# A change to a kernel

A Trainium2 kernel in Tile. Each change is traced through the code before it is run; then its result is given, and at the end why.

## The inputs

From the reference program:

~~~python
D_MODEL = 1024
BATCH = 1
SEQ = 1024
DEPTH = 1
ATT_HEADS = 16
ATT_KV_HEADS = 2
ATT_HEAD_DIM = 64
ATT_WIDTH = ATT_HEADS * ATT_HEAD_DIM
KV_WIDTH = ATT_KV_HEADS * ATT_HEAD_DIM
WINDOW = 128
ATT_BLOCK = 128
REL_BUCKETS = 32
REL_MAX_DIST = 128
SG_GROUPS = 8
SG_CHUNK = 128
SG_WIDTH = 1024
SG_GROUP_DIM = SG_WIDTH // SG_GROUPS
SSM_WIDTH = 2 * D_MODEL
SSM_HEAD_DIM = 64
SSM_HEADS = SSM_WIDTH // SSM_HEAD_DIM
SSM_GROUPS = 4
SSM_STATE = 128
SSM_CONV = 4
SSM_CHUNK = 128
SSM_CONV_DIM = SSM_WIDTH + 2 * SSM_GROUPS * SSM_STATE
N_BRANCHES = 3
IN_SIZES = (ATT_WIDTH, KV_WIDTH, KV_WIDTH, ATT_WIDTH,
            SG_WIDTH, SG_WIDTH, SG_WIDTH,
            SSM_WIDTH, SSM_CONV_DIM, SSM_HEADS,
            N_BRANCHES * D_MODEL)
IN_COLS = sum(IN_SIZES)
EPS = 1e-6
kernel_name = "hybrid_swa_sgu_ssd_gated_merge"
_first_inputs = setup_inputs
_narrow_inputs = setup_inputs
~~~

The reference program's inputs, by name, type and shape:

~~~text
x: float32 [1, 1024, 1024]
w_in: float32 [1, 1024, 13600]
norm_pre: float32 [1, 1024]
norm_post: float32 [1, 1024]
rel_bias: float32 [32, 16]
att_sinks: float32 [1, 16]
sg_ln_g: float32 [1, 1024]
sg_ln_b: float32 [1, 1024]
sg_w: float32 [1, 8, 128, 128]
sg_b: float32 [1, 8, 128]
ssm_conv_w: float32 [1, 4, 3072]
ssm_conv_b: float32 [1, 3072]
ssm_dt_bias: float32 [1, 32]
ssm_a_log: float32 [1, 32]
ssm_d: float32 [1, 32]
ssm_norm_g: float32 [1, 2048]
w_br_att: float32 [1, 1024, 1024]
w_br_sg: float32 [1, 1024, 1024]
w_br_ssm: float32 [1, 2048, 1024]
w_out: float32 [1, 1024, 1024]
~~~

## The kernel

This version passes the check below. Parts that the changes do not touch are left out, as marked.

~~~python
import math
from contextlib import ExitStack
import numpy as np
import concourse.bass as bass
import concourse.tile as tile
from concourse import mybir
from concourse.masks import make_identity
from concourse._compat import with_exitstack
F32 = mybir.dt.float32
F32R = mybir.dt.float32r
AF = mybir.ActivationFunctionType
ALU = mybir.AluOpType
AX = mybir.AxisListType
PSUM = bass.MemoryType.PSUM
DRAM = bass.MemoryType.DRAM
P = 128
S = 1024
D = 1024
NB = S // P
# ... lines 20 to 25 stand in the diff
               ("zs", 1024), ("zm", 2048), ("x", 2048), ("B", 512), ("C", 512), ("dt", 32),
               ("gate", 3072)):
    OFF[_n] = _o
    _o += _w
@with_exitstack
def hybrid_kernel(ctx, tc, t, out):
    nc = tc.nc
    V, A, G, T = nc.vector, nc.scalar, nc.gpsimd, nc.tensor
    ctx.enter_context(tc.manual_schedule(engines={mybir.EngineType.PE}))
    const = ctx.enter_context(tc.tile_pool(name="const", bufs=1))
    dram = ctx.enter_context(tc.tile_pool(name="dram", bufs=1, space=DRAM))
    wp = ctx.enter_context(tc.tile_pool(name="wp", bufs=1))
    ps_mm = ctx.enter_context(tc.tile_pool(name="ps_mm", bufs=3, space=PSUM))
    ps_tr = ctx.enter_context(tc.tile_pool(name="ps_tr", bufs=2, space=PSUM))
    ps_ac = ctx.enter_context(tc.tile_pool(name="ps_ac", bufs=3, space=PSUM))
    def psum(pool, tag):
        return pool.tile([P, 512], F32, name="ps_" + tag, tag=tag)
    ident = const.tile([P, P], F32, name="ident")
    make_identity(nc, ident)
# ... lines 45 to 54 stand in the diff
    def rsqrt(dst, src, scale):
        V.tensor_scalar(dst, src, scale, EPS, op0=ALU.mult, op1=ALU.add)
        G.tensor_tensor(dst, dst, mhalf, op=ALU.pow)
    def load_w(src, pool=wp, bufs=3, eng=V):
        n = src.shape[-1]
        raw = pool.tile([P, n], F32, name="raw", tag="raw", bufs=bufs)
        nc.sync.dma_start(out=raw, in_=src)
        hi = pool.tile([P, n], F32R, name="whi", tag="whi", bufs=bufs)
        lo = pool.tile([P, n], F32R, name="wlo", tag="wlo", bufs=bufs)
        A.copy(hi, raw)
        eng.tensor_tensor(lo, raw, hi.bitcast(F32), op=ALU.subtract)
        return hi, lo
    def ct_unit(src, rhs, evac, cuts=(KT,)):
        def run(ws):
            whi, wlo = ws[0]
            acc = {}
            for k1, half in [(k1, half) for k1 in cuts for half in range(2)]:
                k0 = ([0] + list(cuts))[list(cuts).index(k1)]
                if k0 == 0:
                    acc[half] = psum(ps_mm, "mm")
                ps = acc[half]
                for kt in range(k0, k1):
                    ks = slice(kt * P, (kt + 1) * P)
                    T.matmul(ps, lhsT=whi[:, ks], rhs=rhs(0, kt, half), start=kt == 0, stop=False)
                    T.matmul(ps, lhsT=whi[:, ks], rhs=rhs(1, kt, half), start=False, stop=False)
                    T.matmul(ps, lhsT=wlo[:, ks], rhs=rhs(0, kt, half), start=False, stop=kt == KT - 1)
                if k1 == KT:
                    evac(half, ps)
                yield 5.2 * (k1 - k0) / KT
        return [src], run
    def tc_unit(srcs, lhs, evac, n, mid=None, lead=False):
        def run(ws):
            per = KT // len(ws)
            acc = {}
            plan = [(tt, 0, KT) for tt in range(NB)]
            if lead:
                plan = [(tt, 0, KT - 1) for tt in range(3)] + [(tt, KT - 1, KT) for tt in range(3)] + plan[3:]
            for tt, k0, k1 in plan:
                if k0 == 0:
                    acc[tt] = psum(ps_mm, "mm")
                o = acc[tt][:, :n]
                for kt in range(k0, k1):
                    if mid is not None and kt == KT // 2:
                        mid(tt)
                    whi, wlo = ws[kt // per]
                    ks = slice((kt % per) * n, (kt % per) * n + n)
                    T.matmul(o, lhsT=lhs(0, kt, tt), rhs=whi[:, ks], start=kt == 0, stop=False)
                    T.matmul(o, lhsT=lhs(1, kt, tt), rhs=whi[:, ks], start=False, stop=False)
                    T.matmul(o, lhsT=lhs(0, kt, tt), rhs=wlo[:, ks], start=False, stop=kt == KT - 1)
                if k1 == KT:
                    evac(tt, o)
                yield 2.6 * (k1 - k0) / KT
        return srcs, run
    class Stream:
        def __init__(self):
            self.units, self.loaded, self.cur, self.debt = [], None, None, 0.0
        def add(self, *units):
            self.units.extend(units)
        def _load(self):
            srcs, run = self.units.pop(0)
            return run([load_w(s) for s in srcs])
        def _step(self):
            while True:
                if self.cur is None:
                    if self.loaded is None:
                        if not self.units:
                            return None
                        self.loaded = self._load()
                    self.cur, self.loaded = self.loaded, None
                if self.loaded is None and self.units:
                    self.loaded = self._load()
                c = next(self.cur, None)
                if c is not None:
                    return c
                self.cur = None
        def fill(self, us):
            self.debt += us
            while self.debt > 1.3:
                c = self._step()
                if c is None:
                    self.debt = 0.0
                    return
                self.debt -= c
        def drain(self):
            while self._step() is not None:
# ... lines 140 to 145 stand in the diff
    hp = ph1.enter_context(tc.tile_pool(name="hp", bufs=1, side="right"))
    hT = [hp.tile([P, KT, S], F32R, name=f"hT{i}") for i in range(2)]
    def h_ct(part, kt, half):
        return hT[part][:, kt, half * 512:(half + 1) * 512]
    def h_tc(part, kt, tt):
        return hT[part][:, kt, tt * P:(tt + 1) * P]
    def gate_unit(i, pool):
        def evac(half, ps):
            gt = pool.tile([P, 512], F32, name="gt", bufs=2)
            A.activation(gt, ps, AF.Tanh, scale=0.5)
            nc.sync.dma_start(out=gate_dr[i, :, half * 512:(half + 1) * 512], in_=gt)
        return ct_unit(t["w_gate"][i], h_ct, evac)
    def silu2(dst, ps):
        A.activation(dst, ps, AF.Tanh, scale=0.5)
        V.scalar_tensor_tensor(dst, dst, 1.0, ps, op0=ALU.add, op1=ALU.mult)
    with ExitStack() as es:
        sc = es.enter_context(tc.tile_pool(name="sc", bufs=1))
        acs, etot, dth, edec = (sc.tile([P, NB, 32], F32, name=nm) for nm in ("acs", "etot", "dth", "edec"))
        dsk = sc.tile([P, 16], F32, name="dsk")
        ng = sc.tile([P, 16], F32, name="ng")
        ones = sc.tile([P, P], F32, name="ones")
        V.memset(ones, 1.0)
        ssum = const.tile([P, 32], F32, name="ssum")
        gmask = sc.tile([P, P], F32, name="gmask")
        wcv = sc.tile([P, 24, 4], F32, name="wcv")
        bcv = sc.tile([P, 128], F32, name="bcv")[:, 0:24]
        sp = es.enter_context(tc.tile_pool(name="sp", bufs=1))
        xg, bc, z2 = {}, {}, {}
        def z_unit(g, j):
            def evac(half, ps):
                if j == 0:
                    z2[g, half] = sp.tile([P, 4, 512], F32, name="z2", bufs=2)
                silu2(z2[g, half][:, j, :], ps)
# ... lines 179 to 185 stand in the diff
            def load_x(tt):
                xt = xp.tile([P, D], F32, name="xt", bufs=2)
                for i in range(1 if tt else 2):
                    f = slice(i * 512, (i + 1) * 512) if tt == 0 else slice(0, D)
                    nc.sync.dma_start(out=xt[:, f], in_=t["x"][tt * P:(tt + 1) * P, f])
                return xt
            def norm(tt, xt):
# ... lines 193 to 197 left out
                rs = xp.tile([P, 1], F32, name="rs", bufs=2)
# ... lines 199 to 205 left out
            def flip(tt, hh):
                for i in range(2):
# ... lines 208 to 211 left out
                    src = ps.rearrange("p (k s) -> p k s", k=4)
                    dst = [h[:, i * 4:(i + 1) * 4, tt * P:(tt + 1) * P] for h in hT]
# ... lines 214 to 221 left out
            with tc.manual_schedule(engines={mybir.EngineType.DVE, mybir.EngineType.Activation}):
# ... lines 223 to 226 left out
                flip(0, hh.pop(0))
                first_w(2)
                hh[1] = norm(1, xts.pop(1))
                first_w(3)
            def first_pre(tt):
                if tt + 2 < NB:
                    hh[tt + 2] = norm(tt + 2, load_x(tt + 2))
# ... lines 234 to 248 stand in the diff
            V.tensor_scalar(dsk, dsk, 0.5, None, op0=ALU.mult)
            V.tensor_scalar(ng, ng, 0.5, None, op0=ALU.mult)
            nc.sync.dma_start(out=wcv, in_=t["conv_w"])
            nc.sync.dma_start(out=bcv, in_=t["conv_b"])
            tri = xp.tile([P, P], F32, name="tri")
            V.memset(tri, 1.0)
            G.affine_select(tri, tri, pattern=[[1, P]], compare_op=ALU.is_ge, fill=0.0, base=0,
                            channel_multiplier=-1)
# ... lines 257 to 259 left out
            flat = lambda x: x.rearrange("p c h -> p (c h)")
# ... lines 261 to 269 left out
            s2 = xp.tile([P, n], F32, name="s2")
# ... lines 271 to 276 left out
            V.scalar_tensor_tensor(e, e, 2.0, ab, op0=ALU.mult, op1=ALU.add)
            dt3 = e.rearrange("p (c h) -> p c h", c=NB)
            aneg = xp.tile([P, 32], F32, name="aneg")
            A.activation(aneg, alog, AF.Exp)
            adt = xp.tile([P, NB, 32], F32, name="adt")
            V.scalar_tensor_tensor(adt, dt3, -1.0, aneg.unsqueeze(1).broadcast_to([P, NB, 32]),
                                   op0=ALU.mult, op1=ALU.mult)
            st.fill(10.4)
            ps = psum(ps_ac, "ac")
            T.matmul(ps[:, :n], lhsT=tri, rhs=flat(adt), start=True, stop=True)
            V.tensor_copy(flat(acs), ps[:, :n])
            ps = psum(ps_ac, "ac")
            T.matmul(ps[:, :n], lhsT=lowr, rhs=flat(adt), start=True, stop=True)
            A.activation(flat(edec), ps[:, :n], AF.Exp)
            V.tensor_scalar(flat(edec), flat(edec), 0.5, None, op0=ALU.mult)
            ps = psum(ps_ac, "ac")
            T.matmul(ps[:, :n], lhsT=ones, rhs=flat(adt), start=True, stop=True)
            A.activation(flat(etot), ps[:, :n], AF.Exp)
            V.tensor_scalar(flat(dth), e, 0.5, None, op0=ALU.mult)
            for i in range(2):
                ps = psum(ps_tr, "tr")
                T.transpose(ps[:, :P], flat(acs)[:, i * P:(i + 1) * P], ident)
                at = xp.tile([P, P], F32, name="at", bufs=2)
                A.copy(at, ps[:, :P])
                nc.sync.dma_start(out=acs_dr[i * P:(i + 1) * P, :], in_=at)
        mp = es.enter_context(tc.tile_pool(name="mp", bufs=1, reuse_waits="tile"))
        def conv_unit(g, j):
            ti = (g * 4 + j, 16 + g, 20 + g)[max(j - 3, 0)]
# ... lines 305 to 311 stand in the diff
                    if j >= 4:
                        bc[g, j] = mp.tile([P, S], F32, name="bc", bufs=2)
                xr = bufs["xr"]
                f0 = half * 512
                acc = mp.tile([P, 512], F32, name="acc", bufs=3)
                A.copy(xr[:, 3 + f0:3 + f0 + 512], ps)
                A.activation(acc, ps, AF.Identity, scale=wcv[:, ti, 3:4], bias=bcv[:, ti:ti + 1])
                for k in range(3):
                    V.scalar_tensor_tensor(acc, xr[:, k + f0:k + f0 + 512], wcv[:, ti, k:k + 1], acc,
                                           op0=ALU.mult, op1=ALU.add)
                silu2((xg[g][:, j, :] if j < 4 else bc[g, j])[:, f0:f0 + 512], acc)
# ... lines 323 to 327 left out
        class Mix:
            def __init__(self, g):
                self.g, self.state, self.d = g, None, {}
            def decay(self, c):
                g = self.g
                seg = mp.tile([P, 8, P], F32, name="seg", bufs=3)
                rows = acs_dr[c * 32 + g * 8:c * 32 + g * 8 + 8, :]
                src = rows.rearrange("h l -> (h l)").unsqueeze(0).broadcast_to([P, 8 * P])
                nc.sync.dma_start(out=seg.rearrange("p h l -> p (h l)"), in_=src)
                self.d[c] = {"m": seg}
                if c > 0:
                    ea = mp.tile([P, 4, P], F32, name="ea", bufs=2)
                    for i in range(2):
                        src = rows.rearrange("(j i) l -> i j l", i=2)[i].unsqueeze(0).broadcast_to([64, 4, P])
                        nc.sync.dma_start(out=ea[i * 64:(i + 1) * 64], in_=src)
# ... lines 343 to 351 stand in the diff
                bT, cT = bc[g, 4][:, cs], bc[g, 5][:, cs]
                pg = psum(ps_tr, "tr")
                T.matmul(pg[:, 0:P], lhsT=bT, rhs=cT, start=True, stop=True)
                T.transpose(pg[:, P:2 * P], bT, ident)
                px = psum(ps_tr, "tr")
                for j in range(4):
                    T.transpose(px[:, j * P:(j + 1) * P], xg[g][:, j, cs], ident)
                gt = mp.tile([P, P], F32, name="gtm", bufs=2)
                V.tensor_tensor(gt, pg[:, 0:P], gmask, op=ALU.mult)
                d["b"] = mp.tile([P, P], F32, name="btok", bufs=2)
                A.copy(d["b"], pg[:, P:2 * P])
                d["x"] = mp.tile([P, 512], F32, name="xdt", bufs=2)
                V.tensor_tensor(v8(d["x"]), v8(px), hb(dth, c, g), op=ALU.mult)
                if c + 1 < NB:
                    d["xe"] = mp.tile([P, 512], F32, name="xde", bufs=2)
                    G.tensor_tensor(v8(d["xe"]), v8(d["x"]), hb(edec, c, g), op=ALU.mult)
                d["y"] = mp.tile([P, 4, P], F32, name="y", bufs=3)
                G.tensor_tensor(d["y"], xg[g][:, :, cs], col(dsk, g), op=ALU.mult)
                V.tensor_tensor(d["m"], d["m"], gt.unsqueeze(1).broadcast_to([P, 8, P]), op=ALU.mult)
            def scan(self, c):
                g, d, y = self.g, self.d[c], self.d[c]["y"]
                cs = slice(c * P, (c + 1) * P)
                v4 = lambda x: x.rearrange("p (j l) -> p j l", j=4)
                if c > 0:
                    po = psum(ps_ac, "ac")
                    for j in range(4):
                        js = slice(j * P, (j + 1) * P)
                        T.matmul(po[:, js], lhsT=self.state[:, js], rhs=bc[g, 5][:, cs], start=True, stop=True)
                if c + 1 < NB:
                    pst = psum(ps_ac, "ac")
# ... lines 382 to 388 left out
                    new = mp.tile([P, 512], F32, name="st", bufs=2)
# ... lines 390 to 408 left out
            def sums(self, c):
                pn = psum(ps_tr, "tr")
                T.matmul(pn[:, 0:1], lhsT=self.d.pop(c)["ss"], rhs=ones[:, 0:1], start=True, stop=True)
                A.copy(ssum[:, self.g * 8 + c:self.g * 8 + c + 1], pn[:, 0:1])
        gates = iter(range(24))
        for g in range(4):
# ... lines 415 to 424 stand in the diff
            for i in range(NB + 3):
                if i < NB:
# ... lines 427 to 441 stand in the diff
        def k_evac(half, ps):
            fs = slice(half * 512, (half + 1) * 512)
            for kv in range(2):
                r = slice(kv * 64, (kv + 1) * 64)
                o = slice(64 - kv * 64, 128 - kv * 64)
                khi, klo = kk[kv]
# ... lines 448 to 451 left out
        qs, za = {}, {}
        def q_unit(pr):
            def evac(half, ps):
                if half == 0:
                    qs[pr] = [ac.tile([P, S], F32R, name=f"q{i}", bufs=2) for i in range(2)]
                fs = slice(half * 512, (half + 1) * 512)
                for i in range(2):
                    r = slice(i * 64, (i + 1) * 64)
                    o = slice(64 - i * 64, 128 - i * 64)
                    q = qs[pr][i]
                    A.activation(q[r, fs], ps[r], AF.Copy, scale=0.125)
                    V.scalar_tensor_tensor(q[o, fs], ps[r], 0.125, q[r, fs].bitcast(F32),
                                           op0=ALU.mult, op1=ALU.subtract)
            return ct_unit(t["w_q"][pr], h_ct, evac)
        def za_unit(pr):
            def evac(half, ps):
                if half == 0:
                    za[pr] = ac.tile([P, S], F32, name="za", bufs=3)
                silu2(za[pr][:, half * 512:(half + 1) * 512], ps)
            return ct_unit(t["w_za"][pr], h_ct, evac)
        st.add(ct_unit(t["w_k"], h_ct, k_evac), q_unit(0))
        st.drain()
        st.add(za_unit(0))
        ps = psum(ps_tr, "tr")
# ... lines 476 to 479 left out
        bias = ac.tile([P, 16, P], F32, name="bias")
        nc.sync.dma_start(out=bias, in_=t["rel"])
        sink = ac.tile([P, 128], F32, name="sink")[:, 0:16]
        bcast_load(sink, t["sinks"])
        own = ac.tile([P, 2, P], F32, name="own")
        V.memset(own, 1.0)
# ... lines 486 to 492 stand in the diff
            A.activation(vhl[kv][:, :, 0:64], vsl, AF.Copy, scale=0.5)
            V.scalar_tensor_tensor(vhl[kv][:, :, 64:P], vsl, 0.5, vhl[kv][:, :, 0:64].bitcast(F32),
                                   op0=ALU.mult, op1=ALU.subtract)
        steps, yst = {}, {}
        def att_scores(n):
            pr, b0 = n // 4, (n % 4) * 2
# ... lines 499 to 520 left out
            s4 = s.rearrange("p b i k -> p (b i) k")
# ... lines 522 to 530 left out
        def att_transpose(n):
# ... lines 532 to 540 left out
            for i in range(2):
# ... lines 542 to 546 left out
                G.affine_select(prv, f, pattern=[[0, 4], [-1, P]], compare_op=ALU.is_ge, fill=0.0, base=-1,
                                channel_multiplier=1)
                parts.append((cur, prv))
            steps[n] = parts
        def att_values(n):
# ... lines 552 to 555 left out
            for bb in range(2):
                b = b0 + bb
                o = po[:, bb * 256:(bb + 1) * 256]
                ops = [(b, parts[0][0]), (b, parts[1][0])]
# ... lines 560 to 564 left out
            lo = ac.tile([64, 512], F32, name="lo", bufs=1)
# ... lines 566 to 574 left out
            if n % 4 == 3:
                nc.sync.dma_start(out=y_dr[16 + pr], in_=yst[pr])
        for n in range(32 + 3):
            if n < 32:
                att_scores(n)
                if n % 4 == 0:
# ... lines 581 to 587 stand in the diff
            st.fill(2.6)
            if n >= 3:
# ... lines 590 to 680 stand in the diff
                rsb[0] = py.tile([P, S], F32, name="rsb", bufs=1)
                bcast_load(rsb[0], rs_dr[n // 4 * 8:n // 4 * 8 + 8, :].rearrange("c l -> (c l)"))
            G.tensor_tensor(raw, raw, rsb[0], op=ALU.mult)
        hi, lo = slot(n)
        A.copy(hi, raw)
# ... lines 686 to 691 stand in the diff
        gi = (2, 2, 0, 1)[un]
        gt = {}
        def rhs(part, kt, half):
            return ys[un * 8 + kt][part][:, half * 512:(half + 1) * 512]
        def evac(half, ps):
            if half == 0:
                gt[0] = pz.tile([P, S], F32, name="gld", bufs=2)
                nc.sync.dma_start(out=gt[0], in_=gate_dr[gi * 8 + dd])
            fs = slice(half * 512, (half + 1) * 512)
            m = merged[dd][:, fs]
            if un == 0:
                V.scalar_tensor_tensor(m, gt[0][:, fs], 1.0, ps, op0=ALU.add, op1=ALU.mult)
            else:
# ... lines 705 to 712 stand in the diff
        st.fill(5.2 * 8)
        if un < 3:
            for n in range(un * 8 + 8, un * 8 + 16):
                ys[n] = load_y(n)
        st.drain()
    ms = []
    for kt in range(KT):
        hi, lo = slot(32 + kt)
        A.activation(hi, merged[kt], AF.Copy, scale=0.5)
        V.scalar_tensor_tensor(lo, merged[kt], 0.5, hi.bitcast(F32), op0=ALU.mult, op1=ALU.subtract)
# ... lines 723 to 727 left out
    ssq = pz.tile([P, NB, 4], F32, name="ssq")
    def o_unit(qd):
        def evac(tt, o):
            cs = slice(qd * 256, (qd + 1) * 256)
            sq = pz.tile([P, 256], F32, name="sqo", bufs=1)
            A.activation(sq, o, AF.Square, accum_out=ssq[:, tt, qd:qd + 1])
# ... lines 734 to 740 stand in the diff
            rsqrt(rs, rs, 1.0 / D)
            for i in range(2 if tt == NB - 1 else 1):
                f = slice(i * 512, (i + 1) * 512) if tt == NB - 1 else slice(0, D)
                V.scalar_tensor_tensor(merged[tt][:, f], merged[tt][:, f], rs, xt[:, f],
                                       op0=ALU.mult, op1=ALU.add)
                nc.sync.dma_start(out=out[tt * P:(tt + 1) * P, f], in_=merged[tt][:, f])
        return tc_unit([t["w_out"][qd][i] for i in range(2)], m_tc, evac, 256, lead=qd == 0)
    st.add(*[o_unit(qd) for qd in range(4)])
    st.drain()
# ... lines 750 to 753 left out
def _layout(inp):
    a = {k: np.asarray(v) for k, v in inp.items()}
    w = a["w_in"][0]
    def cols(c0, n):
        return w[:, c0:c0 + n]
    def ct(m, tiles):
        return m.reshape(KT, P, tiles, P).transpose(2, 1, 0, 3).reshape(tiles, P, KT * P)
    def tcl(m, n):
        q = m.shape[1] // n
        return m.reshape(2, 4, P, q, n).transpose(3, 0, 2, 1, 4).reshape(q, 2, P, 4 * n)
    o = {}
    o["x"] = a["x"][0]
    first = np.concatenate([cols(OFF["vs"], 256), cols(OFF["v"], 128), cols(OFF["dt"], 32)], 1)
    o["w_first"] = first.reshape(4, 2, P, 416).transpose(0, 2, 1, 3).reshape(4, P, 832)
    o["w_zm"] = ct(cols(OFF["zm"], 2048), 16)
# ... lines 769 to 777 stand in the diff
                                ct(a["w_br_sg"][0], 8)], 0)
    o["g_pre"] = a["norm_pre"][0]
    o["g_post"] = a["norm_post"][0]
    o["rel"] = a["rel_bias"][_buckets()].transpose(0, 2, 1)
    o["sinks"] = a["att_sinks"][0]
    o["ln_g"] = a["sg_ln_g"][0].reshape(8, P).T
# ... lines 784 to 807 left out
~~~

## The check

Each version is built for the chip and then run in the instruction-level simulator with its race detector on. The run must end, and the outputs must be finite and agree with the reference within bounds. A version can fail by a data race, a semaphore race, a deadlock, NaN or inf, wrong values, a read of memory that it has not written, or a refusal by the build. The simulator fills memory that was never written with NaN and refuses most reads of bytes that still belong to an earlier tile. Tile gives a tile its slot at its first write; tiles of one tag take their slots in the order in which the code first writes them, while other ready work may be reordered; a deadlock over slots is found when the kernel is built.

## Change 1, to the kernel above

~~~diff
--- before.py
+++ after.py
@@ -20,6 +20,8 @@
 KT = D // P
 EPS = 1e-6
 NEG = -1e30
+NGATE = 12
+NPY = 3
 OFF = {}
 _o = 0
 for _n, _w in (("q", 1024), ("k", 128), ("v", 128), ("za", 1024), ("u", 1024), ("vs", 1024),
@@ -45,10 +47,12 @@
     mhalf_row = const.tile([P, 64], F32, name="mhalf_row")
     mhalf = mhalf_row[:, 0:1]
     V.memset(mhalf, -0.5)
+    bst = const.tile([P, NB, 4, 8], F32, name="bst")
     y_dr = dram.tile([32, P, S], F32, name="y_dr")
     gate_dr = dram.tile([24, P, S], F32, name="gate_dr")
     acs_dr = dram.tile([2 * P, P], F32, name="acs_dr")
-    v_dr = dram.tile([P, NB, 384], F32, name="v_dr")
+    v_dr = dram.tile([P, NB, P], F32, name="v_dr")
+    vs_dr = dram.tile([P, NB, D], F32, name="vs_dr")
     rs_dr = dram.tile([32, P], F32, name="rs_dr")
     def bcast_load(dst, src):
         nc.sync.dma_start(out=dst, in_=src.unsqueeze(0).broadcast_to([P, src.shape[-1]]))
@@ -140,6 +144,103 @@
                 pass
             self.debt = 0.0
     st = Stream()
+    class PairStream:
+        AHEAD = 4
+        def __init__(self, pool, lhs):
+            self.pool, self.lhs = pool, lhs
+            self.units, self.raw, self.ops, self.slot = [], {}, {}, None
+            self.prepared = self.done = self.loaded = 0
+            self.debt = 0.0
+        def add(self, *units):
+            self.units.extend(units)
+        def _load(self, u):
+            raw = []
+            for k in range(2):
+                r = wp.tile([P, 1024], F32, name="raw", tag="raw", bufs=3)
+                nc.sync.dma_start(out=r, in_=self.units[u][0][k])
+                raw.append(r)
+            (r1, r2) = raw
+            self.raw[u] = {"B11": r1[:, 0:512], "B12": r1[:, 512:], "B21": r2[:, 0:512], "B22": r2[:, 512:]}
+        def _sum(self, b, out, x, y, op):
+            b[out] = self.pool.tile([P, 512], F32, name="ts", bufs=3)
+            G.tensor_tensor(b[out], b[x], b[y], op=op)
+        def _prepare(self, q):
+            u, i = divmod(q, 7)
+            while self.loaded <= u:
+                self._load(self.loaded)
+                self.loaded += 1
+            b = self.raw[u]
+            if i == 1:
+                self._sum(b, "T3", "B22", "B12", ALU.subtract)
+                self._sum(b, "T2", "T3", "B11", ALU.add)
+                self._sum(b, "T1", "B12", "B11", ALU.subtract)
+                self._sum(b, "T4", "T2", "B21", ALU.subtract)
+            src = b[("B11", "T2", "B21", "T3", "T1", "T4", "B22")[i]]
+            if q % 2 == 0:
+                self.slot = [wp.tile([P, 1024], F32R, name=n, tag=n, bufs=3) for n in ("whi", "wlo")]
+            hi, lo = (x[:, q % 2 * 512:q % 2 * 512 + 512] for x in self.slot)
+            A.copy(hi, src)
+            V.tensor_tensor(lo, src, hi.bitcast(F32), op=ALU.subtract)
+            self.ops[q] = hi, lo
+            if i == 6:
+                del self.raw[u]
+        def _step(self):
+            n = 7 * len(self.units)
+            if self.done >= n:
+                return None
+            while self.prepared < min(n, self.done + 1 + self.AHEAD):
+                self._prepare(self.prepared)
+                self.prepared += 1
+            u, i = divmod(self.done, 7)
+            hi, lo = self.ops.pop(self.done)
+            self.done += 1
+            if i == 0:
+                self.t = {}
+            t = self.t
+            o = psum(ps_mm, "mm")
+            for kt in range(4):
+                ks = slice(kt * P, (kt + 1) * P)
+                h0, h1 = (self.lhs(i, part, kt) for part in range(2))
+                T.matmul(o, lhsT=hi[:, ks], rhs=h0, start=kt == 0, stop=False)
+                T.matmul(o, lhsT=hi[:, ks], rhs=h1, start=False, stop=False)
+                T.matmul(o, lhsT=lo[:, ks], rhs=h0, start=False, stop=kt == 3)
+            def tmp(name):
+                t[name] = self.pool.tile([P, 512], F32, name="tp", bufs=6)
+                return t[name]
+            dst, evac = self.units[u][1]
+            def block(b, eng, x, y, op=ALU.add):
+                d = dst(b)
+                eng.tensor_tensor(d, x, y, op=op)
+                evac(b, d)
+            if i == 0:
+                A.copy(tmp("s1"), o)
+            elif i == 1:
+                V.tensor_tensor(tmp("u2"), t["s1"], o, op=ALU.add)
+            elif i == 2:
+                block(11, V, t["s1"], o)
+            elif i == 3:
+                V.tensor_tensor(tmp("u3"), t["u2"], o, op=ALU.add)
+            elif i == 4:
+                A.copy(tmp("s5"), o)
+                block(22, G, t["u3"], t["s5"])
+                G.tensor_tensor(t["u2"], t["u2"], t["s5"], op=ALU.add)
+            elif i == 5:
+                block(21, V, t["u3"], o, ALU.subtract)
+            else:
+                block(12, V, t["u2"], o)
+            return 2.8
+        def fill(self, us):
+            self.debt += us
+            while self.debt > 1.4:
+                c = self._step()
+                if c is None:
+                    self.debt = 0.0
+                    return
+                self.debt -= c
+        def drain(self):
+            while self._step() is not None:
+                pass
+            self.debt = 0.0
     ph1 = ExitStack()
     edge = ph1.enter_context(tc.tile_pool(name="edge", bufs=1, side="right"))
     edge.tile([P, 120], F32, name="edge_pad")
@@ -179,7 +280,6 @@
             return ct_unit(t["w_zm"][g * 4 + j], h_ct, evac)
         with tc.tile_pool(name="xp", bufs=1) as xp:
             gpre = xp.tile([P, D], F32, name="gpre")
-            vt = xp.tile([P, NB, 384], F32, name="vt")
             dtr = xp.tile([P, NB, 32], F32, name="dtr")
             dtb = xp.tile([P, 32], F32, name="dtb")
             alog = xp.tile([P, 32], F32, name="alog")
@@ -234,15 +334,18 @@
                 if tt + 1 < NB:
                     flip(tt + 1, hh.pop(tt + 1))
             def first_evac(tt, o):
-                A.copy(vt[:, tt, :], o[:, 0:384])
+                vt = xp.tile([P, 384], F32, name="vt", bufs=3)
+                A.copy(vt, o[:, 0:384])
                 V.tensor_tensor(dtr[:, tt, :], o[:, 384:416], dtb, op=ALU.add)
+                V.bn_stats(bst[:, tt, 0, 0:6], vt[:, 0:256])
+                nc.sync.dma_start(out=vs_dr[:, tt, 0:256], in_=vt[:, 0:256])
+                nc.sync.dma_start(out=v_dr[:, tt, :], in_=vt[:, 256:384])
             bcast_load(dtb, t["dt_bias"])
             _, run = tc_unit(None, h_tc, first_evac, 416, mid=first_pre)
             st.add(*[z_unit(0, j) for j in range(4)])
             for _ in run(wfirst):
                 pass
             st.fill(5.2)
-            nc.sync.dma_start(out=v_dr, in_=vt)
             bcast_load(alog, t["a_log"])
             nc.sync.dma_start(out=dsk, in_=t["d_skip"])
             nc.sync.dma_start(out=ng, in_=t["norm_g"])
@@ -305,7 +408,7 @@
             bufs = {}
             def evac(half, ps):
                 if half == 0:
-                    bufs["xr"] = mp.tile([P, S + 128], F32, name="xr", bufs=2)
+                    bufs["xr"] = mp.tile([P, S + 32], F32, name="xr", bufs=2)
                     V.memset(bufs["xr"][:, 0:3], 0.0)
                     if j == 0:
                         xg[g] = mp.tile([P, 4, S], F32, name="xg", bufs=1)
@@ -343,9 +446,9 @@
                     A.activation(ea, ea, AF.Exp)
                     self.d[c]["ea"] = ea
                 for j in range(8):
-                    V.tensor_scalar(seg[:, j, :], seg[:, j, :], acs[:, c, g * 8 + j:g * 8 + j + 1], 0.0,
-                                    op0=ALU.subtract, op1=ALU.min)
-                A.activation(seg, seg, AF.Exp)
+                    A.activation(seg[:, j, :], seg[:, j, :], AF.Relu, scale=-1.0,
+                                 bias=acs[:, c, g * 8 + j:g * 8 + j + 1])
+                A.activation(seg, seg, AF.Exp, scale=-1.0)
             def local(self, c):
                 g, d = self.g, self.d[c]
                 cs = slice(c * P, (c + 1) * P)
@@ -415,10 +518,8 @@
             st.add(*[conv_unit(g, j) for j in (4, 5, 0, 1, 2, 3)])
             st.drain()
             mix = Mix(g)
-            st.add(*[gate_unit(next(gates), mp) for _ in range(5)])
-            if g == 3:
-                st.add(*[gate_unit(next(gates), mp) for _ in range(1)])
-            else:
+            st.add(*[gate_unit(next(gates), mp) for _ in range(6 if g == 3 else 2)])
+            if g < 3:
                 st.add(*[z_unit(g + 1, j) for j in range(4)])
             mix.decay(0)
             st.fill(10.4)
@@ -427,15 +528,23 @@
                     mix.local(i)
                     if i + 1 < NB:
                         mix.decay(i + 1)
-                st.fill(2.6)
+                st.fill(2.2)
                 if 3 <= i:
                     mix.sums(i - 3)
                 if 1 <= i <= NB:
                     mix.scan(i - 1)
-                st.fill(2.6)
+                st.fill(2.2)
         V.tensor_scalar(ssum, ssum, 1.0 / 2048.0, EPS, op0=ALU.mult, op1=ALU.add)
         G.tensor_tensor(ssum, ssum, mhalf.broadcast_to([P, 32]), op=ALU.pow)
         st.drain()
+    vsp = ph1.enter_context(tc.tile_pool(name="vsp", bufs=1, side="right"))
+    def vs_unit(qd):
+        def evac(tt, o):
+            vt = vsp.tile([P, 256], F32, name="vst", bufs=3)
+            A.copy(vt, o)
+            V.bn_stats(bst[:, tt, qd, 0:6], o)
+            nc.sync.dma_start(out=vs_dr[:, tt, qd * 256:(qd + 1) * 256], in_=vt)
+        return tc_unit([t["w_vs"][qd - 1][i] for i in range(2)], h_tc, evac, 256)
     with ExitStack() as es:
         ac = es.enter_context(tc.tile_pool(name="ac", bufs=1, reuse_waits="tile"))
         kk = [[ac.tile([P, S], F32R, name=f"k{i}{j}") for j in range(2)] for i in range(2)]
@@ -486,7 +595,7 @@
         G.affine_select(own, own, pattern=[[0, 2], [-1, P]], compare_op=ALU.is_ge, fill=0.0, base=0,
                         channel_multiplier=1)
         va = ac.tile([P, NB, P], F32, name="va", tag="yst", bufs=2)
-        nc.sync.dma_start(out=va, in_=v_dr[:, :, 256:384])
+        nc.sync.dma_start(out=va, in_=v_dr)
         vhl = [ac.tile([P, NB, P], F32R, name=f"v{i}") for i in range(2)]
         for kv in range(2):
             vsl = va[:, :, kv * 64:(kv + 1) * 64]
@@ -581,7 +690,7 @@
                     if n // 4 + 1 < 8:
                         st.add(q_unit(n // 4 + 1), za_unit(n // 4 + 1))
                     else:
-                        st.add(*[gate_unit(i, ac) for i in gates])
+                        st.add(*[vs_unit(qd) for qd in range(1, 4)])
             st.fill(2.6)
             if 2 <= n < 34:
                 att_transpose(n - 2)
@@ -590,91 +699,129 @@
                 att_values(n - 3)
             if n == 3:
                 st.fill(2.6)
+    es7 = ExitStack()
+    sop = es7.enter_context(tc.tile_pool(name="sop", bufs=1, side="right", reuse_waits="tile"))
+    ep = es7.enter_context(tc.tile_pool(name="ep", bufs=1, side="right", reuse_waits="tile"))
+    sums = {i: [sop.tile([P, 4, 512], F32R, name=f"S{i}{part}") for part in range(2)] for i in (1, 2, 4)}
+    def blk(part, i, j):
+        return hT[part][:, j * 4:(j + 1) * 4, i * 512:(i + 1) * 512]
+    def h_pair(i, part, kt):
+        if i in (1, 4, 6):
+            return sums[{1: 2, 4: 1, 6: 4}[i]][part][:, kt, :]
+        return blk(part, *{0: (0, 0), 2: (0, 1), 3: (1, 0), 5: (1, 1)}[i])[:, kt, :]
+    def split(hi, lo, src):
+        A.copy(hi, src)
+        V.tensor_tensor(lo, src, hi.bitcast(F32), op=ALU.subtract)
+    pst = PairStream(ep, h_pair)
+    with tc.tile_pool(name="bp", bufs=1, reuse_waits="tile") as bp:
+        s3 = [bp.tile([P, 512], F32, name=f"s3{kt}") for kt in range(4)]
+        for kt in range(4):
+            r = {}
+            for i in range(2):
+                for j in range(2):
+                    r[i, j] = bp.tile([P, 512], F32, name=f"r{i}{j}", bufs=2)
+                    G.tensor_tensor(r[i, j], blk(0, i, j)[:, kt, :].bitcast(F32),
+                                    blk(1, i, j)[:, kt, :].bitcast(F32), op=ALU.add)
+            s1, s2, s4 = (bp.tile([P, 512], F32, name=f"s{i}") for i in (1, 2, 4))
+            G.tensor_tensor(s1, r[1, 0], r[1, 1], op=ALU.add)
+            G.tensor_tensor(s2, s1, r[0, 0], op=ALU.subtract)
+            G.tensor_tensor(s3[kt], r[0, 0], r[1, 0], op=ALU.subtract)
+            G.tensor_tensor(s4, r[0, 1], s2, op=ALU.subtract)
+            for i, x in ((1, s1), (2, s2), (4, s4)):
+                split(sums[i][0][:, kt, :], sums[i][1][:, kt, :], x)
+            st.fill(10.4)
         st.drain()
-    py = ctx.enter_context(tc.tile_pool(name="py", bufs=1, reuse_waits="tile"))
+        for kt in range(4):
+            split(blk(0, 1, 0)[:, kt, :], blk(1, 1, 0)[:, kt, :], s3[kt])
     with ExitStack() as es:
         gp = es.enter_context(tc.tile_pool(name="gp", bufs=1, reuse_waits="tile"))
         lng = gp.tile([P, 8], F32, name="lng")
         lnb = gp.tile([P, 8], F32, name="lnb")
-        sgb = gp.tile([P, 8, P], F32, name="sgb")
-        bst = gp.tile([P, NB, 4, 6], F32, name="bst")
-        vs = [gp.tile([P, D], F32, name=f"vs{c}") for c in range(NB)]
-        def layernorm(c):
-            mv = gp.tile([P, 2], F32, name="mv", bufs=2)
-            V.bn_aggr(mv, bst[:, c])
-            rs = gp.tile([P, 1], F32, name="rsv", bufs=2)
-            rsqrt(rs, mv[:, 1:2], 1.0)
-            V.tensor_scalar(vs[c], vs[c], mv[:, 0:1], rs, op0=ALU.subtract, op1=ALU.mult)
-        def vs_unit(qd):
-            def evac(tt, o):
-                A.copy(vs[tt][:, qd * 256:(qd + 1) * 256], o)
-                V.bn_stats(bst[:, tt, qd, :], o)
-                if qd == 3:
-                    layernorm(tt)
-            return tc_unit([t["w_vs"][qd - 1][i] for i in range(2)], h_tc, evac, 256)
-        zs = {}
-        def zs_unit(g):
-            def evac(half, ps):
-                if half == 0:
-                    zs[g] = gp.tile([P, S], F32, name="zs", bufs=2)
-                silu2(zs[g][:, half * 512:(half + 1) * 512], ps)
-            return ct_unit(t["w_zs"][g], h_ct, evac)
-        def u_unit(g):
-            def evac(half, ps):
-                zh = zs[g][:, half * 512:(half + 1) * 512]
-                V.scalar_tensor_tensor(zh, ps, 0.5, zh, op0=ALU.mult, op1=ALU.mult)
-            return ct_unit(t["w_u"][g], h_ct, evac)
+        mv = gp.tile([P, NB, 2], F32, name="mv")
+        rsv = gp.tile([P, NB], F32, name="rsv")
+        ones = gp.tile([P, P], F32, name="ones")
+        V.memset(ones, 1.0)
+        nc.sync.dma_start(out=lng, in_=t["ln_g"])
+        nc.sync.dma_start(out=lnb, in_=t["ln_b"])
+        for c in range(NB):
+            V.bn_aggr(mv[:, c, :], bst[:, c, :, 0:6])
+        V.tensor_scalar(rsv, mv[:, :, 1], EPS, None, op0=ALU.add)
+        G.tensor_tensor(rsv, rsv, mhalf.broadcast_to([P, NB]), op=ALU.pow)
+        zs, us, sg = {}, {}, {}
+        def zu_unit(g):
+            def dst(b):
+                half, which = b // 10 - 1, zs if b % 10 == 1 else us
+                if which is zs:
+                    zs[g, half] = gp.tile([P, 512], F32, name="zs", bufs=4)
+                else:
+                    us[g, half] = gp.tile([P, 512], F32, name="us", bufs=2)
+                return which[g, half]
+            def evac(b, src):
+                if b in (11, 21):
+                    th = gp.tile([P, 512], F32, name="th", bufs=2)
+                    A.activation(th, src, AF.Tanh, scale=0.5)
+                    V.scalar_tensor_tensor(src, th, 1.0, src, op0=ALU.add, op1=ALU.mult)
+                if b in (12, 21):
+                    half = 0 if b == 12 else 1
+                    V.scalar_tensor_tensor(zs[g, half], us.pop((g, half)), 0.5, zs[g, half],
+                                           op0=ALU.mult, op1=ALU.mult)
+            return [t["w_zu"][g][k] for k in range(2)], (dst, evac)
+        def sg_load(g):
+            gs = slice(g * P, (g + 1) * P)
+            vg = gp.tile([P, NB, P], F32, name="vg", bufs=2)
+            nc.sync.dma_start(out=vg, in_=vs_dr[:, :, gs])
+            w = gp.tile([P, P], F32, name="sgw", bufs=2)
+            nc.sync.dma_start(out=w, in_=t["sg_wT"][:, g, :])
+            bb = gp.tile([P, P], F32, name="sgb", bufs=2)
+            bcast_load(bb, t["sg_b"][gs])
+            G.affine_select(w, w, pattern=[[1, P]], compare_op=ALU.is_ge, fill=0.0, base=0, channel_multiplier=-1)
+            G.tensor_tensor(vg, vg, mv[:, :, 0:1].broadcast_to([P, NB, P]), op=ALU.subtract)
+            V.tensor_tensor(vg, vg, rsv.unsqueeze(2).broadcast_to([P, NB, P]), op=ALU.mult)
+            sg[g] = vg, w, bb
         def sg_mix(g):
+            vg, w, bb = sg.pop(g)
+            pw = psum(ps_tr, "tr")
+            T.matmul(pw[:, 0:P], lhsT=ones, rhs=w, start=True, stop=True)
+            V.scalar_tensor_tensor(bb, pw[:, 0:P], lnb[:, g:g + 1], bb, op0=ALU.mult, op1=ALU.add)
             for half in range(2):
                 pm = psum(ps_ac, "ac")
                 for j in range(4):
-                    T.matmul(pm[:, j * P:(j + 1) * P], lhsT=vs[half * 4 + j][:, g * P:(g + 1) * P],
-                             rhs=sgw[:, g, :], start=True, stop=True)
+                    T.matmul(pm[:, j * P:(j + 1) * P], lhsT=vg[:, half * 4 + j, :], rhs=w, start=True, stop=True)
                 yt = gp.tile([P, 4, P], F32, name="yts", bufs=2)
                 V.scalar_tensor_tensor(yt, pm.rearrange("p (j s) -> p j s", j=4), lng[:, g:g + 1],
-                                       sgb[:, g:g + 1, :].broadcast_to([P, 4, P]), op0=ALU.mult, op1=ALU.add)
+                                       bb.unsqueeze(1).broadcast_to([P, 4, P]), op0=ALU.mult, op1=ALU.add)
                 ytf = yt.rearrange("p j s -> p (j s)")
-                V.tensor_tensor(ytf, ytf, zs[g][:, half * 512:(half + 1) * 512], op=ALU.mult)
+                V.tensor_tensor(ytf, ytf, zs.pop((g, half)), op=ALU.mult)
                 nc.sync.dma_start(out=y_dr[24 + g, :, half * 512:(half + 1) * 512], in_=ytf)
-        st.add(*[vs_unit(qd) for qd in range(1, 4)])
-        st.fill(5.2)
-        for c in range(NB):
-            nc.sync.dma_start(out=vs[c][:, 0:256], in_=v_dr[:, c, 0:256])
-            V.bn_stats(bst[:, c, 0, :], vs[c][:, 0:256])
-        nc.sync.dma_start(out=lng, in_=t["ln_g"])
-        nc.sync.dma_start(out=lnb, in_=t["ln_b"])
-        bcast_load(sgb.rearrange("p g s -> p (g s)"), t["sg_b"])
-        sgw = gp.tile([P, 8, P], F32, name="sgw")
-        nc.sync.dma_start(out=sgw, in_=t["sg_wT"])
-        for g in range(8):
-            G.affine_select(sgw[:, g, :], sgw[:, g, :], pattern=[[1, P]], compare_op=ALU.is_ge, fill=0.0,
-                            base=0, channel_multiplier=-1)
-        st.fill(5.2 * 12)
-        ones = gp.tile([P, P], F32, name="ones")
-        V.memset(ones, 1.0)
-        for g in range(8):
-            pw = psum(ps_ac, "ac")
-            T.matmul(pw[:, 0:P], lhsT=ones, rhs=sgw[:, g, :], start=True, stop=True)
-            V.scalar_tensor_tensor(sgb[:, g, :], pw[:, 0:P], lnb[:, g:g + 1], sgb[:, g, :],
-                                   op0=ALU.mult, op1=ALU.add)
+        def gate_pair(n):
+            def tile_(b):
+                return ep.tile([P, 512], F32, name="tp", bufs=6)
+            def evac(b, gt):
+                A.activation(gt, gt, AF.Tanh, scale=0.5)
+                i, half = NGATE + 2 * n + b % 10 - 1, b // 10 - 1
+                nc.sync.dma_start(out=gate_dr[i, :, half * 512:(half + 1) * 512], in_=gt)
+            return [t["w_gp"][n][k] for k in range(2)], (tile_, evac)
+        pst.add(*[zu_unit(g) for g in range(8)])
+        ngp = (24 - NGATE) // 2
+        pst.add(*[gate_pair(n) for n in range(ngp)])
         for g in range(9):
             if g < 8:
-                st.add(zs_unit(g), u_unit(g))
-                st.drain()
+                sg_load(g)
+                pst.fill(2.8 * 3)
             if g > 0:
                 sg_mix(g - 1)
-    ph1.close()
-    pz = ctx.enter_context(tc.tile_pool(name="pz", bufs=1, reuse_waits="tile"))
-    merged = [pz.tile([P, S], F32, name=f"mg{i}") for i in range(8)]
+            if g < 8:
+                pst.fill(2.8 * 4)
+    py = ctx.enter_context(tc.tile_pool(name="py", bufs=1, reuse_waits="tile"))
     spare = {}
     def slot(n):
         if n in spare:
             return spare.pop(n)
         k = n % 12
-        return [(py if k < 4 else pz).tile([P, S], F32R, name=f"y{i}", tag=f"y{i}_{k}") for i in range(2)]
+        return [(py if k < NPY else pz).tile([P, S], F32R, name=f"y{i}", tag=f"y{i}_{k}") for i in range(2)]
     rsb = {}
     def load_y(n, eng=V):
-        raw = py.tile([P, S], F32, name="yraw", bufs=4)
+        raw = py.tile([P, S], F32, name="yraw", bufs=2)
         nc.sync.dma_start(out=raw, in_=y_dr[n])
         if n < 16:
             if n % 4 == 0:
@@ -686,6 +833,13 @@
         eng.tensor_tensor(lo, raw, hi.bitcast(F32), op=ALU.subtract)
         return hi, lo
     ys = {}
+    for n in range(NPY):
+        ys[n] = load_y(n)
+    pst.drain()
+    es7.close()
+    ph1.close()
+    pz = ctx.enter_context(tc.tile_pool(name="pz", bufs=1, reuse_waits="tile"))
+    merged = [pz.tile([P, S], F32, name=f"mg{i}") for i in range(8)]
     for n in range(8, 12):
         spare[n] = slot(n)
     def br_unit(un, dd):
@@ -705,8 +859,8 @@
                 tm = pz.tile([P, 512], F32, name="tm", bufs=2)
                 V.scalar_tensor_tensor(tm, gt[0][:, fs], 1.0, ps, op0=ALU.add, op1=ALU.mult)
                 V.tensor_tensor(m, m, tm, op=ALU.add)
-        return ct_unit(t["w_br"][un * 8 + dd], rhs, evac, (4, 5, 6, 7, KT) if un == dd == 0 else (KT,))
-    for n in range(8):
+        return ct_unit(t["w_br"][un * 8 + dd], rhs, evac, (3, 4, 5, 6, 7, KT) if un == dd == 0 else (KT,))
+    for n in range(NPY, 8):
         ys[n] = load_y(n, G if n in (4, 5) else V)
     for un in range(4):
         st.add(*[br_unit(un, dd) for dd in range(8)])
@@ -734,7 +888,7 @@
             V.tensor_tensor(merged[tt][:, cs], o, gpost[:, cs], op=ALU.mult)
             if qd < 3:
                 return
-            xt = py.tile([P, D], F32, name="xt2", tag="yraw", bufs=4)
+            xt = pz.tile([P, D], F32, name="xt2", bufs=3)
             nc.sync.dma_start(out=xt, in_=t["x"][tt * P:(tt + 1) * P, :])
             rs = pz.tile([P, 1], F32, name="rso", bufs=2)
             V.tensor_reduce(rs, ssq[:, tt, :], axis=AX.X, op=ALU.add)
@@ -769,9 +923,14 @@
     o["w_vs"] = tcl(cols(OFF["vs"], 1024), 256)[1:]
     o["w_out"] = tcl(a["w_out"][0], 256)
     o["w_xbc"] = ct(cols(OFF["x"], 3072), 24)
-    o["w_gate"] = ct(cols(OFF["gate"], 3072), 24)
+    o["w_gate"] = ct(cols(OFF["gate"], P * NGATE), NGATE)
+    def pairs(m, n):
+        return m.reshape(2, 4, P, n, 2, P).transpose(3, 0, 2, 4, 1, 5).reshape(n, 2, P, 1024)
+    o["w_gp"] = pairs(cols(OFF["gate"] + P * NGATE, 3072 - P * NGATE), (24 - NGATE) // 2)
+    zu = np.stack([cols(OFF["zs"], 1024).reshape(D, 8, P), cols(OFF["u"], 1024).reshape(D, 8, P)], 2)
+    o["w_zu"] = pairs(zu.reshape(D, 2048), 8)
     o["w_k"] = ct(cols(OFF["k"], 128), 1)[0]
-    for nm in ("q", "za", "zs", "u"):
+    for nm in ("q", "za"):
         o["w_" + nm] = ct(cols(OFF[nm], 1024), 8)
     wb = a["w_br_ssm"][0]
     o["w_br"] = np.concatenate([ct(wb[:1024], 8), ct(wb[1024:], 8), ct(a["w_br_att"][0], 8),
~~~

### Trace

1. Hunks in order.
- Constants: `NGATE = 12`, `NPY = 3`.
- Const and DRAM: `bst` moves to const as [P,NB,4,8]; `v_dr` shrinks to [P,NB,P]; new `vs_dr`.
- `PairStream`: tags `raw`, `whi`, `wlo` (3 each), `ts` 3, `tp` 6, PSUM `mm`.
- First unit: `vt` becomes a three-slot ring with two DMAs and `bn_stats`.
- `xr` is S+32 wide; `decay` uses Relu then Exp(-x).
- Group loop: 2 gate units (6 for g=3), fills of 2.2; `vsp` opens on the right.
- `va` reads all of `v_dr`; `vs_unit`s replace the last gates.
- New pools `sop`, `ep`, `bp`; S sums, then S3 over a block of `hT`.
- SGU is rebuilt on pairs; gates 12..23 become `gate_pair`.
- `py` opens earlier, `yraw` 4→2, cuts start at 3, `xt2` moves to `pz`.
- Layout: `w_gp`, `w_zu`, shorter `w_gate`.

2. Algebra. With A = h (token half i, K half j), the code forms S1=A21+A22, S2=S1-A11, S3=A11-A21, S4=A12-S2. It forms T3=B22-B12, T2=T3+B11, T1=B12-B11, T4=T2-B21. The products are A11·B11, S2·T2, A12·B21, S3·T3, S1·T1, A22·T4, S4·B22, matching `h_pair` with `{1: 2, 4: 1, 6: 4}`. Then C11=s1+P2, u3=s1+P(S2T2)+P(S3T3), C22=u3+s5, C21=u3-P, C12=u2+s5+P. This is the Winograd form, exact in algebra.

3. Layout. `pairs` reshapes to (2,4,P,n,2,P) and transposes to n, K half, partition, column block, kt, column. So `r1[:, 0:512]` is K half 0, block 0, and `hi[:, ks]` is one kt. In `w_zu`, block 1 is zs and block 2 is u; `b % 10 == 1` picks `zs` and `b // 10 - 1` picks the token half. Block 21 (i=5) finds `us[g,1]` from block 22 (i=4); block 12 (i=6) combines half 0 after block 11. Gates: 2+2+2+6=12, then 12+2n+{0,1} reaches 23. Indices agree.

4. Can `ts` deadlock? T3, T2, T1, T4 need four tiles from three slots. T4 reads T2, so it must take T3's slot, or T1's. T3's last reader is the split at i=3, written later in code. That split needs only T3 and a `whi`/`wlo` pair; pair p waits for matmuls of pair p-3, none of which uses T4 of this unit. ACT, DVE and GpSimd are not manually ordered here, so the split may go first. No cycle.

5. `whi` against PE order. At done=0, q=0..4 use pairs 0,1,2; at done=1, q=5 uses pair 2; at done=2, q=6 wants a fourth pair and pair 0's matmuls (q=0,1) are already issued. A middle trip, done=8: q=12 opens pair 6, reusing pair 3 (q=6,7), also issued. `raw` has three slots with two per unit; unit u's reads need nothing of u+1.

6. `tp` for a gate pair: s1,u2,C11,u3,s5,C22 fill six; C21 takes s1's slot (dead after i=2), C12 takes C11's after its DMA. Closed.

7. z2 is the sharp place: `z2` has `bufs=2`, and z units of g+1 now begin after only two gates. Their evacuation of half 1 would wait for the old half 1, presumably read through `scan(7)` (that line is left out). PE is in manual order, so `mm` with three banks could block it.
Count half-units of 5.2. Before `scan(3)`: 10.4+4·4.4+2.2=30.2 gives 6 steps: 4 gate, z0h0, z0h1. Before `scan(7)`: 10.4+8·4.4+2.2=47.8 gives 9 steps, debt 1.0: also z1h0, z1h1, z2h0. Held until `scan(7)`: z0h1 and z1h1, two banks; the h0 tiles pass through the third once `scan(3)` is done. Slots come from a free pool, so z2h0 takes a freed h0 bank. With `scan(7)` issued, z2h1 can wait safely. No deadlock, with one bank to spare.

8. Decay: Relu(-seg+acs)=max(acs-seg,0), then Exp of its negative equals exp(min(seg-acs,0)). Bias is a [P,1] operand. `xr` top index is 2+512+512=1026, within 1056.

9. Stream left over when `ac` closes. q and za work is at most 10.4+7·20.8=156; the fills through n=34 give 35·5.2+2.6=184.6, so only `vs_unit`s, which use `vsp` and `wp`, remain. They finish by `st.drain()` inside `bp`. Only after it does `split(blk(0, 1, 0)...)` overwrite `hT`; the earlier readers are tracked.

10. SGU timing. `pst.fill(2.8 * 3)` takes 3 steps and `2.8 * 4` takes 4, seven per g, so unit g-1 is complete at `sg_mix(g-1)`. `zs` holds at most 3 or 4 of 4, `vg` 2 of 2. `bst[:, :, 0]` is written by `first_evac`, 1..3 by `vs_unit`, before `bn_aggr`. Its input is now stepped by 8 with 6 used; the Trainium skill does not say whether that instruction minds, but it is an ordinary [P,4,6] pattern. `gp` closes with only gate pairs left, which write to `ep`.

11. Space, limit about 208 KiB. Const 512+256+1024+128=1920; wp 36864; right side 480+65536+3072+49152+18432=136672.
- With `bp` 30720: 206176.
- With `gp` about 31392: 206848.
- With `py` (8192+24576+4096=36864): 212320, about 500 left.
- Final phase: `pz` = 32768+73728+8192+4096+12288+1024+128 = 132224; with `py`, wp and const, 207872 plus a few bytes.
- SSD phase: +1024-768 = +256, total not formable.
- Attention: +1024+3072 against the removed `gt` ring of 4096, net 0.
Tight, yet it fits as far as printed.

12. Ends. `load_y(0..2)` uses k=0..2, all in `py`, before `pz` exists. `es7.close()` precedes `ph1.close()`, in stack order. The cuts 3..8 cover every kt. Gates 16..23 are written by `pst` before the branch units read `gate_dr`. Operands: the GpSimd ops all take SBUF; DVE ops take one PSUM input. `whi`, `wlo` and S tiles are written as F32R.

13. Forecast: a pass. The riskiest change is the earlier z units against three `mm` banks, closed by `st.fill(2.2)`, which leaves only two held banks before `scan(7)`. Next come the roughly 500 spare bytes, the stepped `bn_aggr` input, and rounding in the Winograd sums.

Verdict before the run: it passes the check (chance of passing: 75 in 100).

### Result

The version passed the check. It also gave the right result on a Trainium2 chip.

## Why change 1 passed

A near version produced NaN or inf:

~~~text
NonfiniteError: dt.float32@seg_1371_set+256:[[1024, 128], [1, 128]]_acted has 981 nonfinite elements, 5.987548828125%
~~~

From that version to this one (the hunks that bear on the fault; 3 others are left out):

~~~diff
--- before.py
+++ after.py
@@ -266,5 +262,5 @@
     with ExitStack() as es:
         sc = es.enter_context(tc.tile_pool(name="sc", bufs=1))
-        nacs, etot, dth, edec = (sc.tile([P, NB, 32], F32, name=nm) for nm in ("nacs", "etot", "dth", "edec"))
+        acs, etot, dth, edec = (sc.tile([P, NB, 32], F32, name=nm) for nm in ("acs", "etot", "dth", "edec"))
         dsk = sc.tile([P, 16], F32, name="dsk")
         ng = sc.tile([P, 16], F32, name="ng")
@@ -392,7 +388,5 @@
             ps = psum(ps_ac, "ac")
             T.matmul(ps[:, :n], lhsT=tri, rhs=flat(adt), start=True, stop=True)
-            acs = xp.tile([P, NB, 32], F32, name="acs")
             V.tensor_copy(flat(acs), ps[:, :n])
-            V.tensor_scalar(flat(nacs), flat(acs), -1.0, None, op0=ALU.mult)
             ps = psum(ps_ac, "ac")
             T.matmul(ps[:, :n], lhsT=lowr, rhs=flat(adt), start=True, stop=True)
@@ -453,5 +447,7 @@
                     self.d[c]["ea"] = ea
                 for j in range(8):
-                    A.activation(seg[:, j, :], seg[:, j, :], AF.Exp, bias=nacs[:, c, g * 8 + j:g * 8 + j + 1])
+                    A.activation(seg[:, j, :], seg[:, j, :], AF.Relu, scale=-1.0,
+                                 bias=acs[:, c, g * 8 + j:g * 8 + j + 1])
+                A.activation(seg, seg, AF.Exp, scale=-1.0)
             def local(self, c):
                 g, d = self.g, self.d[c]
@@ -475,6 +471,5 @@
                 d["y"] = mp.tile([P, 4, P], F32, name="y", bufs=3)
                 G.tensor_tensor(d["y"], xg[g][:, :, cs], col(dsk, g), op=ALU.mult)
-                V.scalar_tensor_tensor(d["m"], d["m"], 1.0, gt.unsqueeze(1).broadcast_to([P, 8, P]),
-                                       op0=ALU.min, op1=ALU.mult)
+                V.tensor_tensor(d["m"], d["m"], gt.unsqueeze(1).broadcast_to([P, 8, P]), op=ALU.mult)
             def scan(self, c):
                 g, d, y = self.g, self.d[c], self.d[c]["y"]
~~~

The riskiest numeric place is `decay`. `adt` carries a minus sign, so `acs` falls along tokens, and `seg - acs` is positive for entries that `gmask` later removes. Where the total decay is large, Exp of that difference exceeds fp32.

The passing version computes `AF.Relu, scale=-1.0` with `bias=acs[...]`, which is max(acs - seg, 0), and only then `AF.Exp, scale=-1.0`. Every exponent is at most 0 and every result at most 1. The older `op0=ALU.subtract, op1=ALU.min` did the same.

The near version applied `AF.Exp` at once with `bias=nacs[...]` and clamped afterwards, with `op0=ALU.min` at 1.0 in `local`. Its message names a `seg` tile after an activation, at +256, a 128 by 128 view: block j = 2, with 981 of 16384 elements nonfinite, 5.9875 percent. The check stops at the activation's output, before the min is reached.

The deciding rule, that inf on the way fails, comes from the stated check and the message. On a chip the later min would probably turn inf into 1; not run.

The other narrow place is three `mm` banks against `z2`. With `st.fill(2.2)`, nine half-units are issued before `scan(7)` and two banks are held.

The trace in hindsight. The forecast was right. One line of step 1 is false: `py` does not open earlier. It used to open before `gp`, and now opens after `gp` has closed, though still before `pz`. The space sums of step 11 use the right order, so nothing else depends on that line. Step 8 holds the deciding identity, exp(min(seg-acs,0)), but never says that clamping before Exp is what prevents overflow, and step 13 leaves it out of the risks.

Step 7's counts recompute: 30.2 gives 6 steps, 47.8 gives 9. It rests on left-out `scan` lines ("presumably"). Step 11's sums recompute to 212320 and 207872.

The pass settles the open doubts over the stepped `bn_aggr` input, the roughly 500 spare bytes and the Winograd rounding on the test's inputs.

To carry over. When a change moves a masked decay's subtract and clamp to another engine, check that the clamp still bounds the argument before Exp; a min after Exp comes too late for a check that rejects inf on the way.
